# A change to a kernel

A Trainium2 kernel in Tile. Each change is traced through the code before it is run; then its result is given, and at the end why.

## The inputs

From the reference program:

~~~python
D_MODEL = 1024
BATCH = 1
SEQ = 256
DEPTH = 1
GRID_W = 64
CTX_LEN = 256
N_MIXERS = 3
MIX_SHORTCONV = 0
MIX_HYENA = 1
MIX_ATTN = 2
CONV_W = 3
EPS = 1e-6
HY_ORDER = 2
HY_EMB = 33
HY_BANDS = (HY_EMB - 1) // 2
HY_FILTER_HIDDEN = 64
HY_FAST_DECAY = 0.3
HY_SLOW_DECAY = 1.5
HY_TARGET = 1e-2
HEAD_DIM = 128
N_Q_HEADS = D_MODEL // HEAD_DIM
N_KV_HEADS = 2
Q_PER_KV = N_Q_HEADS // N_KV_HEADS
AXIS_DIM = HEAD_DIM // 2
ROPE_THETA = 10000.0
Q_BLOCK = 128
N_EXPERTS = 16
EC_CAPACITY_FACTOR = 2
D_EXPERT = D_MODEL
POOL_WIDTH = D_MODEL // 2
POOL_WINDOWS = (2, 4, 8, 16)
POOL_GROUPS = len(POOL_WINDOWS)
POOL_GROUP_DIM = POOL_WIDTH // POOL_GROUPS
HEAD_DIM_2 = 64
ATTN_WIDTH = D_MODEL - POOL_WIDTH
ATTN_HEADS = ATTN_WIDTH // HEAD_DIM_2
MIX_WIDTH = POOL_WIDTH + ATTN_WIDTH
MOBA_BLOCK = 256
MOBA_TOPK = 3
Q_CHUNK = 128
MEM_LEN = 256
XATTN_HEADS = 4
XATTN_HEAD_DIM = D_MODEL // XATTN_HEADS
D_FF = 2816
CONV_WIDTH = 3
_drawn_inputs = setup_inputs
def setup_inputs(seed=0):
    out = dict(first_inputs(seed))
    for name, value in second_inputs(seed + 1).items():
        if name != "x":
            out[name + "_2"] = value
    return out
def setup_inputs(seed=0):
    import zlib
    import numpy as np
    out = dict(_drawn_inputs(seed))
    spreads = {}
    factors = {'ada_b': 3.322,
     'norm_g': 3.599,
     'q_norm_g_2': 5.714,
     'k_norm_g_2': 5.043,
     'norm_xattn_g_2': 5.977,
     'norm_mem_g_2': 4.188,
     'xq_norm_g_2': 5.873,
     'xk_norm_g_2': 6.696,
     'conv_b_2': 64.0,
     'pool_scale_2': 8.0,
     'norm_ffn_g_2': 8.0}
    for name, (base, spread) in spreads.items():
        noise = np.random.default_rng([zlib.crc32(name.encode()), seed]).standard_normal(out[name].shape)
        drawn = base * np.exp(spread * noise) if base else spread * noise
        out[name] = jnp.asarray(drawn.astype(out[name].dtype))
    for name, factor in factors.items():
        out[name] = (out[name] * factor).astype(out[name].dtype)
    return out
~~~

## The kernel

This version passes the check below. Parts that the changes do not touch are left out, as marked.

~~~python
from contextlib import ExitStack
import concourse.bass as bass
import concourse.tile as tile
from concourse import mybir
from concourse._compat import with_exitstack
from concourse.bass import ds, ts
F32 = mybir.dt.float32
F32R = mybir.dt.float32r
BF16 = mybir.dt.bfloat16
AF = mybir.ActivationFunctionType
ALU = mybir.AluOpType
AX = mybir.AxisListType
PSUM = bass.MemoryType.PSUM
P = 128
S = 256
D = 1024
KT = D // P
NE = 16
CAP = 32
DFF = 2816
NF = DFF // P
EPS = 1e-6
POOL_WINDOWS = (2, 4, 8, 16)
VECS = [
# ... lines 25 to 38 left out
VOFF = {}
# ... lines 40 to 43 left out
NVEC = _n
COFF = {"ident": 0, "iota": 128, "cos": 160, "sin": 288, "inv": 416, "mask": 480}
NCONST = 608
class Pipe:
    def __init__(self, lag):
        self.lag = lag
        self.q = []
        self.due = []
    def add(self, prep, pe, post=None):
        got = prep() if prep else None
        self.q.append([pe, post, got])
        if len(self.q) > 1:
            self._ready(self.q[-2])
        while len(self.q) > self.lag:
            self._pop()
    def _ready(self, e):
        if e[2] is not None and e[2][-1] is not None:
            e[2][-1]()
            e[2] = (*e[2][:-1], None)
    def job(self, fn, *a):
        self.add(None, lambda: fn(*a))
    def later(self, n, fn, *a):
        self.due.append([n, fn, a])
    def _pop(self):
# ... lines 68 to 79 left out
        for d in due:
            if d[0] <= 0:
                d[1](*d[2])
    def flush(self):
        while self.q:
            self._pop()
        while self.due:
            due, self.due = self.due, []
            for d in due:
                d[1](*d[2])
@with_exitstack
def dit_blocks_kernel(
# ... lines 92 to 113 left out
    outT: bass.AP,
    dbg=None,
):
    nc = tc.nc
    mm = nc.tensor.matmul
    ctx.enter_context(tc.manual_schedule())
    cp = ctx.enter_context(tc.tile_pool(name="cp", bufs=1))
    wr = ctx.enter_context(tc.tile_pool(name="wr", bufs=5))
    sp = ctx.enter_context(tc.tile_pool(name="sp", bufs=3))
    pacc = ctx.enter_context(tc.tile_pool(name="pacc", bufs=4, space=PSUM))
    pb = ctx.enter_context(tc.tile_pool(name="pb", bufs=4, space=PSUM))
    sm = ctx.enter_context(tc.tile_pool(name="sm", bufs=2))
    pipe = Pipe(3)
    vec = cp.tile([P, NVEC], F32, name="vec")
    nc.scalar.dma_start(vec, vecs)
    resid = cp.tile([P, KT, S], F32, name="resid")
    nc.sync.dma_start(resid, xT)
    con = cp.tile([P, 480], F32, name="con")
    nc.scalar.dma_start(con, consts[:, 0:480])
    poolw = cp.tile([P, 4, P], F32, name="poolw")
    qkg = cp.tile([P, 4, 64], F32, name="qkg")
    def V(name, i=0, n=1):
        o = VOFF[name] + i
        return vec[:, o : o + n]
    def C(name, n, i=0):
        o = COFF[name] + i
        return con[:, o : o + n]
    gg = cp.tile([P, 2], F32, name="gg")
    nc.gpsimd.tensor_mul(gg, V("xq_norm_g_2", 0, 2), V("xk_norm_g_2", 0, 2))
    ident = C("ident", P)
    ones = cp.tile([P, 1], F32, name="ones")
    nc.gpsimd.memset(ones, 1.0)
    half = cp.tile([P, 16], F32, name="half")
    nc.gpsimd.memset(half, -0.5)
    identb = cp.tile([P, P], BF16, name="identb")
    nc.gpsimd.tensor_copy(identb, ident)
    maskb = cp.tile([P, P], BF16, name="maskb")
    def actA(n):
        return cp.tile([P, 2, KT, S], F32R, tag="actA", name=n)
    def actB(n):
        return cp.tile([P, 2, KT, S], F32R, tag="actB", name=n)
    def f(ap):
        return ap.bitcast(F32)
    uid = [0]
    def nm(s):
        uid[0] += 1
        return f"{s}_{uid[0]}"
    extra = []
    nload = [0]
    def load(src, pieces=1, cols=False):
        nload[0] += 1
        pool = extra[0] if extra and nload[0] % 6 == 0 else wr
        t = pool.tile([P, 4096], F32, tag=f"w_{pool.name}", name=nm("w"))
        t = t.rearrange("p (a b) -> p a b", b=src.shape[2])[:, 0 : src.shape[1]]
        n = src.shape[2 if cols else 1] // pieces
        for i in range(pieces):
            sl = (slice(None), slice(None), ts(i, n)) if cols else (slice(None), ts(i, n))
            nc.sync.dma_start(t[sl], src[sl])
        return t
    def load_cols(w, c0, pieces=1, cols=False):
        return load(w[:, c0 : c0 + 512].rearrange("(k p) n -> p k n", p=P), pieces, cols)
    def load_rows(w, r0, n=512, pieces=1):
        return load(w[r0 : r0 + n, :].rearrange("(k p) n -> p k n", p=P), pieces)
    def split_w(wap):
        a, b = wap.shape[1], wap.shape[2]
        hi = sp.tile([P, a, b], F32R, tag="whi", name=nm("whi"), bufs=4)
        lo = sp.tile([P, a, b], F32R, tag="wlo", name=nm("wlo"))
        nc.scalar.copy(hi, wap)
        return hi, lo, lambda: nc.vector.tensor_sub(lo, wap, f(hi))
    def bank(pool, n="b"):
        return pool.tile([P, 512], F32, tag=pool.name, name=nm(n))
    def products(ps, hi, lo, act, ks, k0, first, last, **kw):
        for part in (ks[:-1], ks[-1:]):
            for k in part:
                mm(ps, hi[:, k], act[:, 0, k0 + k], start=(first and k == ks[0]), stop=False, **kw)
                mm(ps, hi[:, k], act[:, 1, k0 + k], start=False, stop=False, **kw)
            for k in part:
                mm(ps, lo[:, k], act[:, 0, k0 + k], start=False, stop=(last and k == ks[-1]), **kw)
    def proj_chan(w, act, post, pool=None):
        pool = pool or pb
        box = []
        def pe(hi, lo):
            box.append(bank(pool)[:, 0:S])
            products(box[0], hi, lo, act, range(KT), 0, True, True)
        pipe.add(lambda: split_w(w), pe, lambda: post(box[0]))
    def proj_part(w, act, banks, ms, k0, post=None):
        n = w.shape[1]
        out = lambda m: banks[m % 4][:, ts(m // 4, S)]
        def pe(hi, lo):
            for i, m in enumerate(ms):
                products(
                    out(m), hi[:, :, ts(i, P)], lo[:, :, ts(i, P)], act, range(n), k0, k0 == 0 and m < 4, k0 + n == KT, skip_group_check=True
                )
        def fin():
            for m in ms:
                post(m, out(m))
        pipe.add(lambda: split_w(w), pe, fin if post else None)
    def proj_tok(w, act, post, pool=None):
        pool = pool or pb
        pss = []
        def piece(k2):
            def pe(hi, lo):
                if k2 == 0:
                    pss.extend(bank(pool) for _ in range(2))
                for i in range(2):
                    k = 2 * k2 + i
                    for t in range(2):
                        mm(pss[t], act[:, 0, k, ts(t, P)], hi[:, i], start=(k == 0), stop=False)
                        mm(pss[t], act[:, 1, k, ts(t, P)], hi[:, i], start=False, stop=False)
                for i in range(2):
                    k = 2 * k2 + i
                    for t in range(2):
                        mm(pss[t], act[:, 0, k, ts(t, P)], lo[:, i], start=False, stop=(k == KT - 1))
            def fin():
                if k2 == KT // 2 - 1:
                    for t in range(2):
                        post(t, pss[t])
            pipe.add(lambda: split_w(w[:, 2 * k2 : 2 * k2 + 2]), pe, fin)
        return [lambda k2=k2: piece(k2) for k2 in range(KT // 2)]
    def square(src):
        sq = sm.tile([P, S], F32, tag="sq", name=nm("sq"))
        nc.scalar.activation(sq, src, AF.Square)
        return sq
    def add_square(total, src, first):
        if first:
            nc.scalar.activation(total, src, AF.Square)
        else:
            nc.gpsimd.tensor_add(total, total, square(src))
    def sum_sq(ssp, sq, first=True, last=True):
        for t in range(2):
            mm(ssp[:, t : t + 1], sq[:, ts(t, P)], ones, start=(first and t == 0), stop=last, skip_group_check=True)
    def rstd_of(ss, scale, n):
        a = sm.tile([P, n], F32, tag=f"rs_a{n}", name=nm("rsa"))
        nc.vector.tensor_scalar(a, ss, scale, EPS, ALU.mult, ALU.add)
        r = sm.tile([P, n], F32, tag=f"rs_r{n}", name=nm("rsr"))
        nc.gpsimd.tensor_tensor(r, a, half[:, 0:n], ALU.pow)
        return r
    def bcast_cols(ps, r):
        for t in range(2):
            mm(ps[:, ts(t, P)], r[:, t : t + 1].to_broadcast([P, P]), ident, start=True, stop=True)
    def rstd_bcast(r):
        ps = bank(pb)
        bcast_cols(ps[:, 0:S], r)
        rb = sm.tile([P, S], F32, tag="rb", name=nm("rb"))
        nc.vector.tensor_copy(rb, ps[:, 0:S])
        return rb
    def split_act(act, k, src):
        nc.scalar.copy(act[:, 0, k], src)
        nc.vector.tensor_sub(act[:, 1, k], src, f(act[:, 0, k]))
    def split_scaled(act, k, src, col):
        nc.scalar.activation(act[:, 0, k], src, AF.Copy, scale=col)
        def low():
            nc.vector.scalar_tensor_tensor(act[:, 1, k], src, col, f(act[:, 0, k]), ALU.mult, ALU.subtract)
        return low
    mcol = cp.tile([P, 48], F32, name="mcol")
    siluc = cp.tile([P, 8], F32, name="siluc")
    nc.scalar.activation(siluc, V("c", 0, 8), AF.Silu)
    SH1, SC1, G1, SH2, SC2, G2 = (8 * i for i in range(6))
    moe = ctx.enter_context(ExitStack())
    mo = moe.enter_context(tc.tile_pool(name="mo", bufs=1))
    with (
        tc.tile_pool(name="pa", bufs=1) as pa,
        tc.tile_pool(name="pa2", bufs=2) as pa2,
        tc.tile_pool(name="wx", bufs=1) as wx,
    ):
        extra.append(wx)
        def ada_load(g, q, pieces=1):
            return load(ada_w[256 * q : 256 * q + 256, 2048 * g : 2048 * g + 2048].rearrange("(k p) n -> p k n", p=P), pieces)
        ada_ps = {}
        rows = {}
        def ada_piece(g, q, w):
            if q == 0:
                ada_ps[g] = bank(pacc, "ada")
            for i in range(2):
                k = 2 * q + i
# ... lines 289 to 296 left out
            if q == 3:
                rows[g] = pa2.tile([P, 512], F32, tag="rows", name=nm("rows"), bufs=1)
                nc.vector.tensor_copy(rows[g], ada_ps[g])
        def ada_turn(g):
            tp = bank(pacc, "adat")
            for b in range(4):
                nc.tensor.transpose(tp[:, ts(b, P)], rows[g][:, ts(b, P)], ident)
            nc.vector.tensor_add(
                mcol[:, 16 * g : 16 * g + 16].rearrange("p (j b) -> p j b", b=4),
                tp.rearrange("p (b j r) -> p j b r", b=4, j=4)[:, :, :, 0],
                V("ada_b", 16 * g, 16).rearrange("p (j b) -> p j b", b=4),
            )
        w_ada = [ada_load(0, q, 1 + q // 3) for q in range(4)]
        w_c0 = load_cols(sc_w_in, 1024, pieces=4, cols=True)
        mask = pa.tile([P, P], F32, name="mask")
        rtr = pa.tile([P, KT, NE], F32, name="rtr")
        xn = f(actB("xn")[:, 0])
        tot = pa2.tile([P, S], F32, tag="tot", name="tot0")
# ... lines 315 to 319 left out
        ada_piece(0, 1, w_ada[1])
        rb = rstd_bcast(rstd_of(ssp[:, 0:2], 1.0 / D, 2))
        for k in range(KT):
            nc.vector.tensor_mul(xn[:, k], resid[:, k], rb)
        ada_piece(0, 2, w_ada[2])
        ada_piece(0, 3, w_ada[3])
        ada_turn(0)
        gm = pa.tile([P, 8], F32, name="gm1")
        nc.vector.scalar_tensor_tensor(gm, mcol[:, SC1 : SC1 + 8], 1.0, V("norm_g", 0, 8), ALU.add, ALU.mult)
        h = actA("h")
        def norm1():
            tt = {}
            for k in range(KT + 2):
                if k < KT:
                    nc.scalar.activation(h[:, 0, k], xn[:, k], AF.Identity, scale=gm[:, k : k + 1], bias=mcol[:, SH1 + k : SH1 + k + 1])
                    tt[k] = pa2.tile([P, S], F32, tag="ht", name=nm("ht"), bufs=3)
                    nc.gpsimd.tensor_scalar(tt[k], xn[:, k], gm[:, k : k + 1], mcol[:, SH1 + k : SH1 + k + 1], ALU.mult, ALU.add)
                if k >= 2:
                    nc.vector.tensor_sub(h[:, 1, k - 2], tt[k - 2], f(h[:, 0, k - 2]))
# ... lines 339 to 341 left out
        def post_c(m, ps):
            cs[m] = pa2.tile([P, S], F32, tag="c", name=nm("c"), bufs=4)
            nc.scalar.copy(cs[m], ps)
        pads = [pa.tile([P, S + 2], F32, name=f"pad{i}") for i in range(2)]
        for p in pads:
            nc.gpsimd.memset(p[:, 0:1], 0.0)
            nc.gpsimd.memset(p[:, S + 1 : S + 2], 0.0)
        def post_v(m, ps):
            p = pads[m % 2]
            nc.vector.tensor_mul(p[:, 1 : S + 1], cs[m], ps)
            y = pa2.tile([P, S], F32, tag="y", name=nm("y"), bufs=4)
            nc.vector.tensor_scalar_mul(y, p[:, 0:S], V("sc_conv", m))
            for j in range(1, 3):
                nc.vector.scalar_tensor_tensor(y, p[:, j : j + S], V("sc_conv", 8 * j + m), y, ALU.mult, ALU.add)
            ys[m] = y
        def post_b(m, ps):
            if not z:
                z.append(actB("z"))
            zt = pa2.tile([P, S], F32, tag="zt", name=nm("zt"))
            nc.vector.tensor_mul(zt, ys[m], ps)
            split_act(z[0], m, zt)
        gm2 = pa.tile([P, 8], F32, name="gm2")
        rg = pa.tile([P, KT, NE], F32, name="rg")
        lbias = pa.tile([P, NE], F32, name="lbias")
        tot = pa2.tile([P, S], F32, tag="tot", name="tot1")
        psums = {}
        def post_lat(m, ps):
            nc.vector.scalar_tensor_tensor(resid[:, m], ps, mcol[:, G1 + m : G1 + m + 1], resid[:, m], ALU.mult, ALU.add)
            if m < KT - 1:
                add_square(tot, resid[:, m], m == 0)
            else:
                psums["sq"] = square(resid[:, m])
        def lat_logits(m):
            if m == 0:
                psums["lg"] = bank(pacc, "lg")
            for t in range(2):
                mm(
                    psums["lg"][:, ts(t, NE)],
                    resid[:, m, ts(t, P)],
                    rg[:, m],
                    start=(m == 0 and t == 0),
                    stop=(m == KT - 1),
                    skip_group_check=True,
                )
        def router_gain():
            nc.vector.scalar_tensor_tensor(gm2, mcol[:, SC2 : SC2 + 8], 1.0, V("norm_g", 8, 8), ALU.add, ALU.mult)
            nc.vector.tensor_mul(rg, rtr, gm2.rearrange("p (k e) -> p k e", e=1).to_broadcast([P, KT, NE]))
            lb = bank(pacc, "lb")
            for k in range(KT):
                mm(lb[:, 0:NE], mcol[:, SH2 + k : SH2 + k + 1].to_broadcast([P, P]), rtr[:, k], start=(k == 0), stop=(k == KT - 1))
            nc.vector.tensor_copy(lbias, lb[:, 0:NE])
            nc.gpsimd.tensor_copy(maskb, mask)
        def lat_end():
            psums["ss"] = bank(pacc, "ss")
            sum_sq(psums["ss"], tot, True, False)
            sum_sq(psums["ss"], psums["sq"], False, True)
        n = 0
        for hf in range(2):
            for c0, post in ((1024, post_c), (2048, post_v), (0, post_b)):
                w = load_cols(sc_w_in, c0 + 512 * hf) if n else w_c0
                wa = ada_load((n - 1) // 4 + 1, (n - 1) % 4) if n else None
                for i in range(4):
                    m = 4 * hf + i
                    proj_chan(w[:, :, ts(i, P)], h, lambda ps, m=m, post=post: post(m, ps))
                    if n == 0 and i == 0:
                        norm1()
                        nc.scalar.dma_start(mask, consts[:, 480:608])
                        nc.scalar.dma_start(rtr, router.rearrange("(k p) e -> p k e", p=P))
                    if wa is not None and i == 2:
                        pipe.job(ada_piece, (n - 1) // 4 + 1, (n - 1) % 4, wa)
                        if n == 5:
# ... lines 413 to 418 left out
        for m in range(KT):
            proj_chan(w_so[m // 4][:, :, ts(m % 4, P)], z[0], lambda ps, m=m: post_lat(m, ps))
            if m in (0, 2, 4):
                pipe.job(ada_piece, 2, 1 + m // 2, wa[m // 2])
            if m == 5:
                pipe.add(None, lambda: ada_turn(2), router_gain)
            if m == 6:
                for i in range(4):
                    pipe.job(lat_logits, i)
        for i in range(4, KT):
            pipe.job(lat_logits, i)
        pipe.job(lat_end)
        pipe.flush()
        extra.clear()
        if dbg: dbg("lat1", resid)
        rc = rstd_of(psums["ss"][:, 0:2], 1.0 / D, 2)
        logit = pa.tile([P, 2, NE], F32, name="logit")
        for t in range(2):
            nc.vector.scalar_tensor_tensor(logit[:, t], psums["lg"][:, ts(t, NE)], rc[:, t : t + 1], lbias, ALU.mult, ALU.add)
        rbp = bank(pb)
        bcast_cols(rbp[:, 0:S], rc)
        mx = pa.tile([P, 2], F32, name="mx")
        nc.vector.reduce_max(mx, logit, axis=AX.X)
        nmx = pa.tile([P, 2], F32, name="nmx")
        nc.vector.tensor_scalar_mul(nmx, mx, -1.0)
        rb = sm.tile([P, S], F32, tag="rb", name=nm("rb"))
        nc.vector.tensor_copy(rb, rbp[:, 0:S])
        ex = pa.tile([P, 2, NE], F32, name="ex")
        sums = pa.tile([P, 2], F32, name="sums")
        for t in range(2):
            nc.scalar.activation(ex[:, t], logit[:, t], AF.Exp, bias=nmx[:, t : t + 1], accum_out=sums[:, t : t + 1])
        rsum = pa.tile([P, 2], F32, name="rsum")
        nc.vector.reciprocal(rsum, sums)
        aff = mo.tile([P, 2, NE], F32, name="aff")
        for t in range(2):
            nc.vector.tensor_scalar_mul(aff[:, t], ex[:, t], rsum[:, t : t + 1])
        at_ps = bank(pb, "at")
        for t in range(2):
            nc.tensor.transpose(at_ps[0:NE, ts(t, P)], aff[:, t], ident)
        cur = pa2.tile([NE, S], F32, tag="cur", name="cur0")
        nc.vector.tensor_copy(cur, at_ps[0:NE, 0:S])
        h2 = f(actB("h2")[:, 0])
        h2t = f(actA("h2t")[:, 0]).rearrange("p k s -> p (k s)").rearrange("p (t c) -> p t c", t=2)
        for k in range(KT):
            t = pa2.tile([P, S], F32, tag="ht", name=nm("ht"), bufs=3)
            nc.gpsimd.tensor_mul(t, resid[:, k], rb)
            nc.scalar.activation(h2[:, k], t, AF.Identity, scale=gm2[:, k : k + 1], bias=mcol[:, SH2 + k : SH2 + k + 1])
        for q in range(2):
            for t in range(2):
                tp = bank(pb, "tp")
                for i in range(4):
                    nc.tensor.transpose(tp[:, ts(i, P)], h2[:, 4 * q + i, ts(t, P)], ident)
                nc.scalar.copy(h2t[:, t, ts(q, 512)], tp)
        for r in range(CAP // 8):
            m8 = pa.tile([NE, 8], F32, name=f"m8_{r}")
            nc.vector.max(m8, cur)
            nxt = pa2.tile([NE, S], F32, tag="cur", name=f"cur{r + 1}")
            nc.vector.match_replace(nxt, m8, cur, -1.0)
            cur = nxt
        sel = pa.tile([NE, S], F32, name="sel")
        nc.vector.tensor_scalar(sel, cur, 0.0, None, ALU.is_lt)
        cs_ = pa.tile([NE, S], F32, name="cs_")
        nc.vector.tensor_tensor_scan(cs_, sel, sel, 0.0, ALU.add, ALU.bypass)
        nc.vector.tensor_mul(cs_, cs_, sel)
        sl_ps = bank(pacc, "sl")
        for t in range(2):
            nc.tensor.transpose(sl_ps[:, ts(t, NE)], cs_[:, ts(t, P)], ident[0:NE, 0:NE])
        slot = pa.tile([P, 2, NE], F32, name="slot")
        nc.vector.tensor_copy(slot.rearrange("p t e -> p (t e)"), sl_ps[:, 0 : 2 * NE])
        if dbg: dbg("slot", slot); dbg("aff", aff)
        onehot = [mo.tile([P, 2, 4, CAP], F32, name=f"onehot{i}") for i in range(4)]
        for q in range(4):
# ... lines 491 to 497 left out
    mx = moe.enter_context(tc.tile_pool(name="mx", bufs=1))
    xs = [mx.tile([P, KT, 4 * CAP], F32, name=f"xs{i}") for i in range(4)]
    def gather(q):
        for k4 in range(2):
            ps = bank(pb, "gx")
            for i in range(4):
                for t in range(2):
# ... lines 505 to 510 left out
                    )
            (nc.scalar.copy if k4 else nc.vector.tensor_copy)(xs[q][:, 4 * k4 : 4 * k4 + 4].rearrange("p k n -> p (k n)"), ps)
    gather(0)
    kvt = [None]
    sqk = {}
    m_act = []
    def mem_norm():
        w = load(memT)
        ssm = bank(pb, "ssm")
        for k in range(KT):
            sum_sq(ssm, square(w[:, k]), k == 0, k == KT - 1)
        mrb = rstd_bcast(rstd_of(ssm[:, 0:2], 1.0 / D, 2))
        m_act.append(actB("m_act"))
        for k in range(KT):
            nc.vector.scalar_tensor_tensor(w[:, k], w[:, k], V("norm_mem_g_2", k), mrb, ALU.mult, ALU.mult)
            split_act(m_act[0], k, w[:, k])
    def mem_keys(q):
        if q == 0:
            kvt[0] = cp.tile([P, 2, KT, S], F32, tag="actA", name="kvt")
        xkT = kvt[0][:, 0]
        w = load_cols(w_xkv, 512 * q)
        def post_xk(m, ps):
            nc.vector.tensor_scalar_mul(xkT[:, m], ps, gg[:, m % 2 : m % 2 + 1])
            sqk[m] = square(ps)
        def norm(head):
            ssk = bank(pb, "ssk")
            for i in range(2):
                sum_sq(ssk, sqk[2 * head + i], i == 0, i == 1)
            r = rstd_of(ssk[:, 0:2], 1.0 / 256, 2)
            bp = bank(pb, "bk")[:, 0:S]
            bcast_cols(bp, r)
            for i in range(2):
                nc.vector.tensor_mul(xkT[:, 2 * head + i], xkT[:, 2 * head + i], bp)
        for i in range(4):
            m = 4 * q + i
            proj_chan(w[:, :, ts(i, P)], m_act[0], lambda ps, m=m: post_xk(m, ps))
            if i == 3:
                pipe.job(norm, 2 * q)
        pipe.job(norm, 2 * q + 1)
        pipe.flush()
    def mem_values(q):
        xv = kvt[0][:, 1].rearrange("p k s -> p (k s)").rearrange("p (t d) -> p t d", t=2)
        w = load_cols(w_xkv, 1024 + 512 * q)
        for j in proj_tok(w, m_act[0], lambda t, ps: nc.scalar.copy(xv[:, t, ts(q, 512)], ps)):
            j()
        pipe.flush()
    def gathers():
        for q in range(1, 4):
            gather(q)
    beside = {0: gathers, 1: mem_norm}
    for q in range(2):
        beside[2 + q] = lambda q=q: mem_keys(q)
        beside[4 + q] = lambda q=q: mem_values(q)
    nc.scalar.dma_start(poolw, pool_w.rearrange("g c d -> c g d"))
    nc.scalar.dma_start(qkg, qk_g.to_broadcast([P, 4, 64]))
    with tc.tile_pool(name="pe", bufs=2) as pe:
        acc = [bank(pacc, "acc") for _ in range(4)]
        for e in range(NE):
            q4, e4 = e // 4, e % 4
            stp = bank(pb, "stp")
            rep = pe.tile([P, 2, P], F32, tag="rep", name=nm("rep"))
            nc.gpsimd.tensor_copy(
                rep.rearrange("p t (j r) -> p t j r", j=4),
                onehot[q4][:, :, e4].rearrange("p t (j r) -> p t j r", j=1).to_broadcast([P, 2, 4, CAP]),
# ... lines 575 to 589 left out
            for t in range(2):
                nc.tensor.transpose(stp[:, ts(t, P)], rep[:, t], ident)
            for t in range(2):
                mm(stp[:, S : S + 1], rep[:, t], aff[:, t, e : e + 1], start=(t == 0), stop=(t == 1))
            st = pe.tile([P, S], F32R, tag="st", name=nm("st"))
            nc.vector.tensor_copy(st, stp[:, 0:S])
            gcol = pe.tile([P, 1], F32, tag="gcol", name=nm("gcol"))
            nc.vector.tensor_copy(gcol, stp[:, S : S + 1])
            sil = pe.tile([P, 256], F32, tag="sil", name=nm("sil"))
            nc.scalar.activation(sil, gu[:, 0], AF.Silu)
            hid = pe.tile([P, 256], F32, tag="hid", name=nm("hid"))
            nc.vector.tensor_mul(hid, sil, gu[:, 1])
            tp = bank(pb, "hT")
            for a in range(2):
                nc.tensor.transpose(tp[:, ts(a, P)], hid[:, ts(a, P)], ident)
            hT = pe.tile([P, 256], F32, tag="hT", name=nm("hT"))
            nc.vector.tensor_copy(hT, tp[:, 0:256])
            yp = bank(pb, "yp")
            for hf in range(2):
                wt = load_rows(w_downe[e], 512 * hf, pieces=4 if e == NE - 1 and hf else 1)
                for i in range(4):
                    k = 4 * hf + i
# ... lines 612 to 619 left out
            y = [pe.tile([P, 256], F32R, tag=f"y{i}", name=nm("y")) for i in range(2)]
            nc.scalar.activation(y[0], yp[:, 0:256], AF.Copy, scale=gcol)
            nc.vector.scalar_tensor_tensor(y[1], yp[:, 0:256], gcol, f(y[0]), ALU.mult, ALU.subtract)
            for j in range(4):
                for c2 in range(2):
# ... lines 625 to 639 left out
    tp_ = tl.enter_context(tc.tile_pool(name="tp", bufs=1))
    def actC(n):
        return tp_.tile([P, 2, KT, S], F32R, tag="actC", name=n)
    rcb = {}
    totals = {}
    def finish_latent(key, act, gain):
        totals[key] = tp_.tile([P, S], F32, tag="tot", name=f"tot_{key}")
        low = []
        def post(m, ps):
            if key == "mix":
                nc.vector.scalar_tensor_tensor(resid[:, m], ps, mcol[:, G2 + m : G2 + m + 1], resid[:, m], ALU.mult, ALU.add)
            else:
                nc.vector.tensor_add(resid[:, m], ps, resid[:, m])
            low.append(split_scaled(act, m, resid[:, m], V(gain, m)))
            if m:
                low.pop(0)()
            add_square(totals[key], resid[:, m], m == 0)
            if m == KT - 1:
                low.pop(0)()
        return post
    def latent_rstd(key):
        ssp = bank(pb, "ss")
        sum_sq(ssp, totals[key])
        rcb[key] = rstd_of(ssp[:, 0:2], 1.0 / D, 2)
    with tc.tile_pool(name="mi", bufs=1) as px, tc.tile_pool(name="mi2", bufs=2) as px2:
        cosg = px.tile([P, 2, 2, 64], F32, name="cosg")
        sing = px.tile([P, 2, 2, 64], F32, name="sing")
        for t in range(2):
            nc.gpsimd.tensor_mul(cosg[:, t], qkg[:, 0:2], C("cos", 64, 64 * t).rearrange("p (a d) -> p a d", a=1).to_broadcast([P, 2, 64]))
            nc.gpsimd.tensor_mul(sing[:, t], qkg[:, 2:4], C("sin", 64, 64 * t).rearrange("p (a d) -> p a d", a=1).to_broadcast([P, 2, 64]))
        qT = px.tile([P, 4, S], F32, name="qT")
        kT = px.tile([P, 4, S], F32, name="kT")
        vt = px.tile([P, 2, 512], F32, name="vt")
        wk = load_cols(w_in, 1024, pieces=4)
        wq, wv, wu = (load_cols(w_in, c) for c in (512, 1536, 0))
        def hd(ap):
            return ap.rearrange("p (h d) -> p h d", d=64)
        def big(n):
            return px2.tile([P, 512], F32, tag="big", name=nm(n), bufs=5)
        xg = actB("xg")
        post_moe = finish_latent("mix", xg, "norm_mix_g_2")
        def lat2(m):
            post_moe(m, acc[m // 2][:, ts(m % 2, 256)])
        def rstd_mix_b():
            rcb["b"] = rstd_bcast(rcb["mix"])
        turned = {}
        def post_qk(which, t, ps):
# ... lines 687 to 690 left out
            ss = px2.tile([P, 8], F32, tag="ss8", name=nm("ss8"))
            cb = cosg[:, t, which].rearrange("p (h d) -> p h d", h=1)
            sb = sing[:, t, which].rearrange("p (h d) -> p h d", h=1)
            box = []
            def norm():
                nc.vector.reduce_sum(ss, hd(t1), axis=AX.X)
                box.append(rstd_of(ss, 1.0 / 64, 8))
            def rope():
                nc.vector.tensor_mul(hd(raw), hd(raw), box[0].rearrange("p (h d) -> p h d", d=1).to_broadcast([P, 8, 64]))
                t2 = big("t2")
                nc.gpsimd.tensor_mul(hd(t2)[:, :, 0:32], hd(raw)[:, :, 32:64], sb[:, :, 0:32].to_broadcast([P, 8, 32]))
                nc.gpsimd.tensor_mul(hd(t2)[:, :, 32:64], hd(raw)[:, :, 0:32], sb[:, :, 32:64].to_broadcast([P, 8, 32]))
                nc.vector.tensor_mul(hd(t1), hd(raw), cb.to_broadcast([P, 8, 64]))
                box.append(t2)
            def fin():
                nc.vector.tensor_add(t1, t1, box[1])
                turned[which, t] = t1
            pipe.later(1, norm)
            pipe.later(2, rope)
            pipe.later(3, fin)
        def turn_qk(which, t):
            tp = bank(pb, "qkT")
            for i in range(4):
                nc.tensor.transpose(tp[:, ts(i, P)], turned[which, t][:, ts(i, P)], ident)
            nc.scalar.copy((kT if which else qT)[:, :, ts(t, P)], tp.rearrange("p (i n) -> p i n", i=4))
        kj = proj_tok(wk, xg, lambda t, ps: post_qk(1, t, ps))
        qj = proj_tok(wq, xg, lambda t, ps: post_qk(0, t, ps), pool=pacc)
        vj = proj_tok(wv, xg, lambda t, ps: nc.scalar.activation(vt[:, t], ps, AF.Copy, scale=rcb["mix"][:, t : t + 1]), pool=pacc)
        pooled = {}
        def post_u(g, ps):
            win = POOL_WINDOWS[g]
            u = px2.tile([P, 16 + S], F32, tag="u", name=nm("u"), bufs=1)
            nc.gpsimd.memset(u[:, 0:16], 0.0)
            nc.vector.tensor_mul(u[:, 16:], ps, rcb["b"])
            s = u
            step = 1
            while step < win:
                n = px2.tile([P, 16 + S], F32, tag="win", name=nm("win"))
                nc.gpsimd.memset(n[:, 0:16], 0.0)
                nc.gpsimd.tensor_add(n[:, 16:], s[:, 16:], s[:, 16 - step : 16 - step + S])
                s = n
                step *= 2
            pl = px2.tile([P, S], F32, tag="pl", name=nm("pl"))
            nc.gpsimd.tensor_mul(pl[:, 0:16], s[:, 16:32], C("inv", 16, 16 * g))
            nc.gpsimd.tensor_sub(pl[:, 0:16], pl[:, 0:16], u[:, 16:32])
            def fin():
                nc.vector.scalar_tensor_tensor(pl[:, 16:], s[:, 32:], 1.0 / win, u[:, 32:], ALU.mult, ALU.subtract)
                pooled[g] = pl
            pipe.later(1, fin)
        cat = actC("cat")
        def pool_mix(g):
            ps = bank(pb, "pool")[:, 0:S]
            mm(ps, poolw[:, g], pooled[g], start=True, stop=True)
            pipe.later(1, split_scaled(cat, g, ps, V("pool_scale_2", g)))
        st_ = {}
        def scores(hp):
            sps = [bank(pacc, "s") for _ in range(2)]
            for t in range(2):
                for i in range(2):
                    o = sps[i][:, P * t : P * t + P * (t + 1)]
                    mm(o, qT[ts(i, 64), hp, ts(t, P)], kT[ts(i, 64), hp, 0 : P * (t + 1)], start=True, stop=False, skip_group_check=True)
                for i in range(2):
                    mm(sps[i][:, 2 * P * t : 2 * P * t + P], identb, maskb, start=False, stop=True, skip_group_check=True)
            mxs = px2.tile([P, 4], F32, tag="mxs", name=nm("mxs"))
            for i in range(2):
                nc.vector.reduce_max(mxs[:, 2 * i : 2 * i + 1], sps[i][:, 0:P], axis=AX.X)
                nc.vector.reduce_max(mxs[:, 2 * i + 1 : 2 * i + 2], sps[i][:, P : 3 * P], axis=AX.X)
            nc.vector.tensor_scalar_mul(mxs, mxs, -0.125)
            pr = [big("pr") for i in range(2)]
            sums = px2.tile([P, 4], F32, tag="sums", name=nm("sums"))
            for i in range(2):
                for t in range(2):
                    c = slice(2 * i + t, 2 * i + t + 1)
                    sl = slice(P * t, P * t + P * (t + 1))
                    nc.scalar.activation(pr[i][:, sl], sps[i][:, sl], AF.Exp, bias=mxs[:, c], scale=0.125, accum_out=sums[:, c])
            def norm():
                nc.vector.reciprocal(sums, sums)
                dg = px2.tile([P, 4, P], F32, tag="dg", name=nm("dg"), bufs=1)
                for c in range(4):
                    nc.gpsimd.tensor_scalar(dg[:, c], ident, sums[:, c : c + 1], None, ALU.mult)
                st_[hp] = pr, dg
            pipe.later(1, norm)
        def turn_p(hp):
            pr, dg = st_[hp]
            st_[hp] = []
            for i in range(2):
                tp = bank(pb, "pT")
                for b in range(3):
                    mm(tp[:, ts(b, P)], pr[i][:, ts(b, P)], dg[:, 2 * i + (b > 0)], start=True, stop=True)
                pT = big("pT")
                if i:
                    nc.scalar.copy(pT[:, 0 : 3 * P], tp[:, 0 : 3 * P])
                else:
                    nc.vector.tensor_copy(pT[:, 0 : 3 * P], tp[:, 0 : 3 * P])
                st_[hp].append(pT)
        def weigh(hp):
            o_ps = bank(pb, "o")
            for i in range(2):
                h0 = 128 * hp + 64 * i
                mm(o_ps[ts(i, 64), 0:S], vt[:, 0, h0 : h0 + 64], st_[hp][i][:, 0:S], start=True, stop=False, skip_group_check=True)
            for i in range(2):
                h0 = 128 * hp + 64 * i
                mm(o_ps[ts(i, 64), P:S], vt[:, 1, h0 : h0 + 64], st_[hp][i][:, S : S + P], start=False, stop=True, skip_group_check=True)
            split_act(cat, 4 + hp, o_ps[:, 0:S])
        def uj(g):
            proj_chan(wu[:, :, ts(g, P)], xg, lambda ps: post_u(g, ps))
        job = pipe.job
        kj[0]()
# ... lines 799 to 805 left out
        kj[3]()
        if dbg: dbg("lat2", resid)
        qj[0]()
        qj[1]()
        qj[2]()
        job(rstd_mix_b)
        qj[3]()
        job(turn_qk, 1, 0)
        job(turn_qk, 1, 1)
        vj[0]()
        vj[1]()
        vj[2]()
        job(turn_qk, 0, 0)
        job(turn_qk, 0, 1)
        vj[3]()
        job(scores, 0)
        uj(3)
        job(scores, 1)
        uj(2)
        job(turn_p, 0)
        job(scores, 2)
        uj(1)
        job(pool_mix, 3)
        job(weigh, 0)
        job(turn_p, 1)
        job(scores, 3)
        uj(0)
        job(weigh, 1)
        job(turn_p, 2)
        job(pool_mix, 2)
        job(weigh, 2)
        job(pool_mix, 1)
        xg2 = actB("xg2")
        post_wo = finish_latent("x", xg2, "norm_xattn_g_2")
        w_o = [load_cols(w_out, 512 * q) for q in range(2)]
        w_o_ = [w_o[m // 4][:, :, ts(m % 4, P)] for m in range(KT)]
        job(turn_p, 3)
        job(pool_mix, 0)
        job(weigh, 3)
        if dbg: pipe.flush(); dbg("cat", f(cat[:, 0]))
        proj_chan(w_o_[0], cat, lambda ps: post_wo(0, ps))
        proj_chan(w_o_[1], cat, lambda ps: post_wo(1, ps))
        proj_chan(w_o_[2], cat, lambda ps: post_wo(2, ps))
    with tc.tile_pool(name="cx", bufs=1) as px, tc.tile_pool(name="cx2", bufs=2) as px2:
        for m in range(3, KT):
            proj_chan(w_o_[m], cat, lambda ps, m=m: post_wo(m, ps))
        if dbg: pipe.flush(); dbg("lat3", resid)
        rc2 = px.tile([P, 2], F32, name="rc2")
        xqT = px.tile([P, KT, S], F32, name="xqT")
        scq = px.tile([P, 4, 2], F32, name="scq")
        def rstd_x():
            latent_rstd("x")
            nc.vector.tensor_mul(rc2, rcb["x"], rcb["x"])
        def post_xq(m, ps):
            nc.vector.tensor_copy(xqT[:, m], ps)
            if m % 2 == 0:
                sqk[m // 2] = px2.tile([P, S], F32, tag="sqk", name=nm("sqk"))
            add_square(sqk[m // 2], ps, m % 2 == 0)
        def xq_sums(head):
            ssq = bank(pb, "ssq")
            sum_sq(ssq, sqk[head])
            t = px2.tile([P, 2], F32, tag="t2", name=nm("t2"))
            nc.vector.tensor_mul(t, ssq[:, 0:2], rc2)
            r = rstd_of(t, 1.0 / 256, 2)
            pipe.later(1, lambda: nc.vector.scalar_tensor_tensor(scq[:, head], r, 1.0 / 16, rcb["x"], ALU.mult, ALU.mult))
        def xscores(head):
            sps = bank(pb, "xs").rearrange("p (t n) -> p t n", t=2)
            for t in range(2):
                for i in range(2):
                    mm(sps[:, t], xqT[:, 2 * head + i, ts(t, P)], xkT[:, 2 * head + i], start=(i == 0), stop=(i == 1))
            mxs = px2.tile([P, 2], F32, tag="mxs", name=nm("mxs"))
            nc.vector.reduce_max(mxs, sps, axis=AX.X)
            nc.vector.scalar_tensor_tensor(mxs, mxs, -1.0, scq[:, head], ALU.mult, ALU.mult)
            pr = px2.tile([P, 2, S], F32, tag="pr", name=nm("pr"))
            sums = px2.tile([P, 2], F32, tag="sums", name=nm("sums"))
            for t in range(2):
                c = slice(t, t + 1)
                nc.scalar.activation(pr[:, t], sps[:, t], AF.Exp, bias=mxs[:, c], scale=scq[:, head, c], accum_out=sums[:, c])
            def norm():
                nc.vector.reciprocal(sums, sums)
                dg = px2.tile([P, 2, P], F32, tag="dg", name=nm("dg"))
                for t in range(2):
                    nc.gpsimd.tensor_scalar(dg[:, t], ident, sums[:, t : t + 1], None, ALU.mult)
                st_[head] = pr, dg
            pipe.later(1, norm)
        def xturn(head):
            pr, dg = st_[head]
            tp = bank(pb, "xpT")
            for b in range(2):
                for t in range(2):
                    mm(tp[:, b * S + t * P : b * S + t * P + P], pr[:, t, ts(b, P)], dg[:, t], start=True, stop=True)
            pT = px2.tile([P, 2, S], F32, tag="pT", name=nm("pT"))
            nc.scalar.copy(pT.rearrange("p b s -> p (b s)"), tp)
            st_[head] = pT
        def xweigh(head):
            for i in range(2):
                o_ps = bank(pb, "xo")[:, 0:S]
                for b in range(2):
                    mm(o_ps, xv[:, b, 256 * head + P * i : 256 * head + P * i + P], st_[head][:, b], start=(b == 0), stop=(b == 1))
                split_act(oact, 2 * head + i, o_ps)
        oact = actC("oact")
        w_q = [load_cols(w_xq, 512 * q) for q in range(2)]
        def xq(m):
            proj_chan(w_q[m // 4][:, :, ts(m % 4, P)], xg2, lambda ps: post_xq(m, ps))
        xq(0)
        xq(1)
# ... lines 912 to 927 left out
        w_o2 = [load_cols(w_xo, 512 * q) for q in range(2)]
        xo_acc = [bank(pacc, "xoa") for _ in range(4)]
        xg3 = actB("xg3")
        post_xo = finish_latent("f", xg3, "norm_ffn_g_2")
        def xo(m):
            proj_part(w_o2[m // 4][:, 0:4, ts(m % 4, P)], oact, xo_acc, [m], 0)
        def xo4(q, k0):
            proj_part(w_o2[q][:, k0 : k0 + 2], oact, xo_acc, range(4 * q, 4 * q + 4), k0, post_xo if k0 == 6 else None)
        job(xweigh, 1)
        job(xq_sums, 3)
# ... lines 938 to 953 left out
    with tc.tile_pool(name="fp", bufs=2) as fp:
        xo4(1, 6)
        if dbg: pipe.flush(); dbg("lat4", resid)
        acc = None
        cvs = {}
        hds = {}
        def rstd_f_b():
            rcb["fb"] = rstd_bcast(rcb["f"])
        def post_up(fi, a, ps):
            if a == 0:
                cvs[fi] = fp.tile([P, 2, S], F32, tag="cv", name=nm("cv"), bufs=3)
            cv = cvs[fi]
            ch = a * NF + fi
            u = fp.tile([P, S], F32, tag="u", name=nm("u"), bufs=3)
            nc.vector.tensor_mul(u, ps, rcb["fb"])
            nc.scalar.activation(cv[:, a], u, AF.Identity, scale=V("conv_w_2", 88 + ch), bias=V("conv_b_2", ch))
            def taps():
                nc.vector.scalar_tensor_tensor(cv[:, a, 1:S], u[:, 0 : S - 1], V("conv_w_2", 44 + ch), cv[:, a, 1:S], ALU.mult, ALU.add)
                nc.vector.scalar_tensor_tensor(cv[:, a, 2:S], u[:, 0 : S - 2], V("conv_w_2", ch), cv[:, a, 2:S], ALU.mult, ALU.add)
                if a == 0:
                    nc.scalar.activation(cv[:, 0], cv[:, 0], AF.Silu)
                else:
                    nc.vector.tensor_mul(cv[:, 0], cv[:, 0], cv[:, 1])
                    hds[fi] = fp.tile([P, 2, 1, S], F32R, tag="hd", name=nm("hd"), bufs=4)
                    split_act(hds[fi], 0, cv[:, 0])
            pipe.later(1, taps)
        def down_pe(fi, hi, lo):
            h_ = hds[fi]
            for m in range(8):
                o = acc[m // 2][:, ts(m % 2, 256)]
                mm(o, hi[:, m], h_[:, 0, 0], start=(fi == 0 and m % 2 == 0), stop=False, skip_group_check=True)
                mm(o, hi[:, m], h_[:, 1, 0], start=False, stop=False, skip_group_check=True)
                mm(o, lo[:, m], h_[:, 0, 0], start=False, stop=(fi == NF - 1), skip_group_check=True)
        wds = {}
        def down(fi):
            if fi % 4 == 0:
                wds[fi // 4] = load_rows(w_down, P * fi, min(512, DFF - P * fi))
            pipe.add(
                lambda: split_w(wds[fi // 4][:, fi % 4].rearrange("p (m n) -> p m n", m=8)),
                lambda hi, lo: down_pe(fi, hi, lo),
            )
        for fi in range(NF):
            if fi % 2 == 0:
                t = wr.tile([P, 4096], F32, tag="w_wr", name=nm("w"))
# ... lines 998 to 1003 left out
            for a in range(2):
                c0 = a * 256 + (fi % 2) * P
                def post(ps, fi=fi, a=a):
                    if fi:
                        post_up(fi, a, ps)
                    else:
                        pipe.later(3 - 2 * a, post_up, fi, a, ps)
                proj_chan(wt[:, :, c0 : c0 + P], xg3, post)
                if fi == 0:
                    job((latent_rstd, rstd_f_b)[a], *(("f",) if a == 0 else ()))
            if fi == 1:
                acc = [bank(pacc, "facc") for _ in range(4)]
            if fi >= 2:
                down(fi - 2)
        down(NF - 2)
        down(NF - 1)
        pipe.flush()
        for m in range(KT):
            o = fp.tile([P, S], F32, tag="o", name=nm("o"), bufs=8)
            nc.vector.tensor_add(o, acc[m // 2][:, ts(m % 2, 256)], resid[:, m])
            (nc.sync if m % 2 else nc.scalar).dma_start(outT[ts(m, P), :], o)
def _constants():
    import numpy as np
    con = np.zeros((P, NCONST), np.float32)
    con[:, 0:128] = np.eye(P, dtype=np.float32)
    q, k = np.arange(P)[:, None], np.arange(P)[None, :]
    con[:, 480:608] = np.where(k <= q, 0.0, -1e30)
    con[:, 128:160] = np.arange(1, CAP + 1, dtype=np.float32)
# ... lines 1032 to 1070 left out
def kernel(**inputs):
# ... lines 1072 to 1076 left out
    args = [
        nc.dram_tensor(f"in_{n}", v.shape, mybir.dt.from_np(v.dtype), kind="ExternalInput").ap() for n, v in arrays.items()
    ]
    out = nc.dram_tensor("outT", (D, S), F32, kind="ExternalOutput").ap()
# ... lines 1081 to 1085 left out
~~~

## The check

Each version is built for the chip and then run in the instruction-level simulator with its race detector on. The run must end, and the outputs must be finite and agree with the reference within bounds. A version can fail by a data race, a semaphore race, a deadlock, NaN or inf, wrong values, a read of memory that it has not written, or a refusal by the build. The simulator fills memory that was never written with NaN and refuses most reads of bytes that still belong to an earlier tile. Tile gives a tile its slot at its first write; tiles of one tag take their slots in the order in which the code first writes them, while other ready work may be reordered; a deadlock over slots is found when the kernel is built.

## Change 1, to the kernel above

~~~diff
--- before.py
+++ after.py
@@ -254,7 +254,7 @@
     def rstd_bcast(r):
         ps = bank(pb)
         bcast_cols(ps[:, 0:S], r)
-        rb = sm.tile([P, S], F32, tag="rb", name=nm("rb"))
+        rb = sm.tile([P, S], F32, tag="rb", name=nm("rb"), bufs=1)
         nc.vector.tensor_copy(rb, ps[:, 0:S])
         return rb
     def split_act(act, k, src):
@@ -441,7 +441,7 @@
         nc.vector.reduce_max(mx, logit, axis=AX.X)
         nmx = pa.tile([P, 2], F32, name="nmx")
         nc.vector.tensor_scalar_mul(nmx, mx, -1.0)
-        rb = sm.tile([P, S], F32, tag="rb", name=nm("rb"))
+        rb = sm.tile([P, S], F32, tag="rb", name=nm("rb"), bufs=1)
         nc.vector.tensor_copy(rb, rbp[:, 0:S])
         ex = pa.tile([P, 2, NE], F32, name="ex")
         sums = pa.tile([P, 2], F32, name="sums")
@@ -730,7 +730,7 @@
                 nc.gpsimd.tensor_add(n[:, 16:], s[:, 16:], s[:, 16 - step : 16 - step + S])
                 s = n
                 step *= 2
-            pl = px2.tile([P, S], F32, tag="pl", name=nm("pl"))
+            pl = px2.tile([P, S], F32, tag="pl", name=nm("pl"), bufs=3)
             nc.gpsimd.tensor_mul(pl[:, 0:16], s[:, 16:32], C("inv", 16, 16 * g))
             nc.gpsimd.tensor_sub(pl[:, 0:16], pl[:, 0:16], u[:, 16:32])
             def fin():
@@ -763,13 +763,14 @@
                     c = slice(2 * i + t, 2 * i + t + 1)
                     sl = slice(P * t, P * t + P * (t + 1))
                     nc.scalar.activation(pr[i][:, sl], sps[i][:, sl], AF.Exp, bias=mxs[:, c], scale=0.125, accum_out=sums[:, c])
-            def norm():
-                nc.vector.reciprocal(sums, sums)
-                dg = px2.tile([P, 4, P], F32, tag="dg", name=nm("dg"), bufs=1)
-                for c in range(4):
-                    nc.gpsimd.tensor_scalar(dg[:, c], ident, sums[:, c : c + 1], None, ALU.mult)
-                st_[hp] = pr, dg
-            pipe.later(1, norm)
+            st_[hp] = pr, sums
+        def diag(hp):
+            pr, sums = st_[hp]
+            nc.vector.reciprocal(sums, sums)
+            dg = px2.tile([P, 4, P], F32, tag="dg", name=nm("dg"), bufs=1)
+            for c in range(4):
+                nc.vector.tensor_scalar_mul(dg[:, c], ident, sums[:, c : c + 1])
+            st_[hp] = pr, dg
         def turn_p(hp):
             pr, dg = st_[hp]
             st_[hp] = []
@@ -822,33 +823,46 @@
         uj(3)
         job(scores, 1)
         uj(2)
+        job(diag, 0)
+        uj(1)
         job(turn_p, 0)
+        job(diag, 1)
         job(scores, 2)
-        uj(1)
+        job(weigh, 0)
+        uj(0)
+        job(turn_p, 1)
         job(pool_mix, 3)
-        job(weigh, 0)
-        job(turn_p, 1)
+        job(diag, 2)
         job(scores, 3)
-        uj(0)
+        job(pool_mix, 2)
         job(weigh, 1)
-        job(turn_p, 2)
-        job(pool_mix, 2)
-        job(weigh, 2)
-        job(pool_mix, 1)
         xg2 = actB("xg2")
         post_wo = finish_latent("x", xg2, "norm_xattn_g_2")
         w_o = [load_cols(w_out, 512 * q) for q in range(2)]
-        w_o_ = [w_o[m // 4][:, :, ts(m % 4, P)] for m in range(KT)]
+        wo_acc = [bank(pacc, "woa") for _ in range(4)]
+        def wo(m, k0):
+            proj_part(w_o[m // 4][:, k0 : k0 + 4, ts(m % 4, P)], cat, wo_acc, [m], k0, post_wo if k0 else None)
+        job(pool_mix, 1)
+        job(turn_p, 2)
+        job(diag, 3)
+        job(pool_mix, 0)
+        job(weigh, 2)
+        wo(0, 0)
+        wo(1, 0)
         job(turn_p, 3)
-        job(pool_mix, 0)
+        wo(2, 0)
+        wo(3, 0)
         job(weigh, 3)
-        if dbg: pipe.flush(); dbg("cat", f(cat[:, 0]))
-        proj_chan(w_o_[0], cat, lambda ps: post_wo(0, ps))
-        proj_chan(w_o_[1], cat, lambda ps: post_wo(1, ps))
-        proj_chan(w_o_[2], cat, lambda ps: post_wo(2, ps))
+        wo(4, 0)
+        wo(5, 0)
+        wo(6, 0)
+        wo(7, 0)
+        wo(0, 4)
+        wo(1, 4)
+        wo(2, 4)
     with tc.tile_pool(name="cx", bufs=1) as px, tc.tile_pool(name="cx2", bufs=2) as px2:
         for m in range(3, KT):
-            proj_chan(w_o_[m], cat, lambda ps, m=m: post_wo(m, ps))
+            wo(m, 4)
         if dbg: pipe.flush(); dbg("lat3", resid)
         rc2 = px.tile([P, 2], F32, name="rc2")
         xqT = px.tile([P, KT, S], F32, name="xqT")
@@ -885,7 +899,7 @@
                 nc.vector.reciprocal(sums, sums)
                 dg = px2.tile([P, 2, P], F32, tag="dg", name=nm("dg"))
                 for t in range(2):
-                    nc.gpsimd.tensor_scalar(dg[:, t], ident, sums[:, t : t + 1], None, ALU.mult)
+                    nc.vector.tensor_scalar_mul(dg[:, t], ident, sums[:, t : t + 1])
                 st_[head] = pr, dg
             pipe.later(1, norm)
         def xturn(head):
~~~

### Trace

1. The hunks, in order.
 - `rstd_bcast` and the router: tag "rb" in `sm` drops from 2 slots to 1.
 - `post_u`: tag "pl" in `mi2` grows from 2 to 3.
 - `scores`: the deferred `norm` becomes a job `diag(hp)`, and the `dg` multiply moves from gpsimd to vector.
 - Schedule: the attention jobs are reordered. The output projection becomes `wo(m, k0)`, two K-halves into four `pacc` banks `wo_acc`. The dbg line goes.
 - "cx": `wo(m, 4)` replaces `proj_chan` for m = 3..7.
 - `xscores`: `dg` multiply moves to vector.

2. "rb", one slot. Its printed users in order are the first norm's `rb`, the router's `rb`, `mrb`, `rcb["b"]` and `rcb["fb"]`. Could two be live at once? The first is read by the `xn` multiplies, before the router. The router's is read by `nc.gpsimd.tensor_mul(t, resid[:, k], rb)`, before the expert loop that runs `mem_norm`. `mrb` ends inside `mem_norm`. `rcb["b"]` is last read in `post_u(0)`, long before `rstd_f_b`. The lifetimes are disjoint, and both tile() calls say `bufs=1`.

3. Space. [128, 256] F32 is 1024 bytes per partition. `sm` loses 1024 and `mi2` gains 1024, so the total while "mi" is open is unchanged; elsewhere it falls.

4. "pl", three slots. `post_u` runs for g = 3, 2, 1, 0, and `pl` for g = 0 needs the slot of g = 3, freed by the matmul of `pool_mix(3)`. The jobs run uj(0), turn_p(1), pool_mix(3), so the gpsimd first write can stand waiting on a later matmul. Is there a cycle? `_pop` is partly left out, but the jobs between are known. `turn_p(1)` needs `pr` and `dg` of head pair 1, and `dg` now comes from vector in `diag(1)`, earlier. Its copies go to vector and scalar. `fin(0)`, which waits for gpsimd, is not needed by `pool_mix(3)`, whose input is `pooled[3]`. The bank for `pool_mix(3)` is four `pb` tiles after `weigh(0)`'s (weigh0, uj0, two pT), and that one is released by scalar and vector reads emitted before `fin(0)`. No gpsimd work lies between, so the matmul runs and gpsimd resumes.

5. "u" has one slot. `u` for g = 1 needs `fin(2)`, due one pop after uj(2), that is with `diag(0)`. `u` for g = 0 needs `fin(1)`, due with `turn_p(0)`. Both precede their users.

6. "big", five slots, by hand.
 - scores(0), scores(1): pr0 and pr1 take 4.
 - turn_p(0): pT0[0] takes the fifth; pT0[1] takes pr0[0]'s, since its three matmuls are already issued. One slot is then free (pr0[1]).
 - scores(2): pr2[0] takes it; pr2[1] waits for pT0[0], freed by weigh(0), the next job. Can weigh(0) run while scalar waits there? Its inputs are `vt` and pT0, both ready, and its bank takes the slot of uj(2), released by vector. Tensor goes on, and scalar follows.
 - turn_p(1): live are pr1, pr2 (4); the free slot and pr1[0]'s serve pT1.
 - scores(3): pr3[0] takes the free slot; pr3[1] waits for weigh(1), behind pool_mix(2). pool_mix(2) takes uj(0)'s bank (read by vector), weigh(1) takes the first pT bank of turn_p(1) (copied by vector). Neither needs the stalled scalar.
 - turn_p(2) and turn_p(3): at most four are live before each, so they fit.
 No cycle over slots.

7. `diag` and `sums`. `scores` leaves `st_[hp] = pr, sums`; `diag` replaces it with `pr, dg`; `turn_p` unpacks that. The order diag(hp) before turn_p(hp) holds for all four: diag0/turn0, diag1/turn1, diag2/turn2, diag3/turn3. `sums` has 2 slots: sums2 needs diag(0) and sums3 needs diag(1), each earlier. `dg` has one slot: diag(1) follows turn_p(0), diag(2) follows turn_p(1), diag(3) follows turn_p(2).

8. Legality of the new multiply. `nc.vector.tensor_scalar_mul(dg[:, c], ident, sums[:, c : c + 1])` has one SBUF tensor, one [P, 1] scalar and an SBUF output, all F32 and starting at partition 0. The Trainium skill's vector engine page lets a scalar be a [P, 1] operand per partition. The engine must not read `sums` stale after the reciprocal; that page says program order alone is not enough there, and Tile puts in the wait by tracking the read after write. The same form in `xscores` closes likewise.

9. `wo` accumulation. `out(m)` is bank m % 4, columns 0:256 for m < 4 and 256:512 above. n = 4. `start` is set only for k0 == 0, m < 4 and k == 0. Does that clear another's partial sum? The PSUM page of the Trainium skill states that such a start clears the written bits of the whole bank, and a matmul without it overwrites where the bit is clear. wo(0..3, 0) start the four banks; wo(4..7, 0) come after all of these, find clear bits and overwrite. wo(m, 4) adds: k index 4..7, `stop` at 4 + 4 == KT. No later start touches these banks before they are read.

10. wo(m, 0) reads k 0..3, the pooled groups; the last is `pool_mix(0)`, whose `later(1, ...)` low half comes before wo(0, 0). wo(m, 4) reads 4..7; weigh(3) precedes wo(4, 0), hence wo(0, 4). Each byte has a writer first.

11. `pacc` slots. `wo_acc` is made by tile() while scores(3) is still queued. Does it steal slots? A slot is given at first write: scores(3) writes first, then wo(0, 0). wo_acc[0], [1] follow scores(2)'s exps, [2], [3] follow scores(3)'s. `xo_acc` follows post_wo(7). Those reads close the lifetimes.

12. `post_wo` runs for m = 0..7 in order, so the `low` list and `totals` behave as before. Its vector read of one bank half and tensor's write of the other are kept apart by Tile's same-bank tracking. Split tiles: three queued entries plus one new make 4 `whi` and 3 `wlo`, as provided.

13. Leaving "mi": the queue then holds wo(0..2, 4), which touch `cat`, `wo_acc`, `resid` and `xg2`, none in "mi" or "mi2"; weigh(3) has already been popped.

14. Forecast. No fault was found. The riskiest access is the fourth `pl` first write waiting on a later `pool_mix(3)`; it is closed, since `diag(1)` comes earlier and nothing on gpsimd stands between. Left-out `_pop` lines leave some doubt. A pass is expected.

Verdict before the run: it passes the check (chance of passing: 87 in 100).

### Result

The version passed the check.

## Why change 1 passed

A near version deadlocked:

~~~text
DeadlockException: Deadlock detected!
Tile w_846_6003 (needed by I-6004, InstDMACopy from kernel.py::171) is waiting for a slot of tag 'w_wr' of pool 'wr' (bufs=5); all of that tag's slots are held by w_587_4624, w_719_5273, w_720_5275, w_782_5625, w_783_5627.
Tile pl_694_5158 (needed by I-5159, InstTensorTensor from kernel.py::734) is waiting for a slot of tag 'pl' of pool 'mi2' (bufs=2); all of that tag's slots are held by pl_674_5046, pl_688_5114.
If the tiles on a line above must be live at the same time, raise bufs= for their tag or give some of them another tag.
  line 1095, in kernel: with tile.TileContext(nc) as tc:
~~~

From that version to this one:

~~~diff
--- before.py
+++ after.py
@@ -255,5 +255,5 @@
         ps = bank(pb)
         bcast_cols(ps[:, 0:S], r)
-        rb = sm.tile([P, S], F32, tag="rb", name=nm("rb"))
+        rb = sm.tile([P, S], F32, tag="rb", name=nm("rb"), bufs=1)
         nc.vector.tensor_copy(rb, ps[:, 0:S])
         return rb
@@ -442,5 +442,5 @@
         nmx = pa.tile([P, 2], F32, name="nmx")
         nc.vector.tensor_scalar_mul(nmx, mx, -1.0)
-        rb = sm.tile([P, S], F32, tag="rb", name=nm("rb"))
+        rb = sm.tile([P, S], F32, tag="rb", name=nm("rb"), bufs=1)
         nc.vector.tensor_copy(rb, rbp[:, 0:S])
         ex = pa.tile([P, 2, NE], F32, name="ex")
@@ -731,5 +731,5 @@
                 s = n
                 step *= 2
-            pl = px2.tile([P, S], F32, tag="pl", name=nm("pl"))
+            pl = px2.tile([P, S], F32, tag="pl", name=nm("pl"), bufs=3)
             nc.gpsimd.tensor_mul(pl[:, 0:16], s[:, 16:32], C("inv", 16, 16 * g))
             nc.gpsimd.tensor_sub(pl[:, 0:16], pl[:, 0:16], u[:, 16:32])
~~~

The place most likely to break was the pooling tile `pl` against `pool_mix(3)`, which moved behind `turn_p(1)`. The near version differs in the two `rb` slots and the `pl` line, and its message names a `pl` first write waiting while two tiles hold both slots. The names are likely g = 3 and 2 holding, g = 1 waiting.

With two slots, `pl` for g = 1 needs `pool_mix(3)` to read `pooled[3]`. Its first gpsimd write stalls, and the vector `fin(1)`, queued by `pipe.later(1, fin)`, writes the same tile and so waits too. `job(diag, 1)` comes after it on vector, `turn_p(1)` needs that `dg`, and tensor reaches `pool_mix(3)` only after `turn_p(1)`. That closes the cycle. The `w_wr` line is likely the downstream stall of weight loads.

`name=nm("pl"), bufs=3` gives g = 1 a third slot. Only g = 0 then waits for `pool_mix(3)`. Its `fin(0)` follows `diag(1)` on vector, and the bank for `pool_mix(3)` is the one of `weigh(0)`, whose reads also come before it. The rule is from the code and the message: a slot's release must not need the waiting write, or work held behind that write. The pop timing rests on partly left-out `_pop`.

On a chip. No chip run of this version is shown, and a pass in the simulator leaves that open.

The trace in hindsight. The forecast was right. Step 4 decided it: it took `pl` for g = 0 as the waiting write and followed `turn_p(1)`, `diag(1)` and the bank of `weigh(0)` to show that none stands behind `fin(0)`. Steps 4, 5 and 10 rest on `_pop`, partly left out, for when `later` work is due. The run settles the step 14 doubt about those lines for this build. Step 4 did not set out the two-slot case, in which g = 1 waits and `fin(1)` precedes `diag(1)`.

To carry over. When a consumer job is moved later in a pipelined schedule, count how many tiles of its input's tag are written before it. For the first that must wait, follow the in-order work queued behind it to see whether the releasing job needs any of that.
